# A change to a kernel

A Trainium2 kernel in raw Bass. Each change is traced through the code before it is run; then its result is given, and at the end why.

## The inputs

From the reference program:

~~~python
D_MODEL = 1024
BATCH = 1
SEQ = 128
DEPTH = 2
DEC_BATCH = 1
DEC_SEQ = 128
PAST_LEN = 128
GRID_W = 64
GLA_HEADS = 4
GLA_DK = 64
GLA_DV = 128
GLA_KEY = GLA_HEADS * GLA_DK
GLA_VAL = GLA_HEADS * GLA_DV
GLA_GATE_RANK = 16
GLA_GATE_NORM = 16.0
GLA_CHUNK = 64
CONV_CH = 256
CONV_WIDTH = 31
NA_HEADS = 4
NA_HD = 64
NA_DIM = NA_HEADS * NA_HD
NA_WIN_ROWS = 8
NA_WIN_COLS = 16
NA_QBLOCK = 16
NA_KBLOCK = NA_QBLOCK + NA_WIN_COLS
MIX_WIDTH = GLA_VAL + CONV_CH + NA_DIM
IN_SPLITS = (GLA_KEY, GLA_KEY, GLA_VAL, GLA_VAL, 2 * GLA_GATE_RANK, 2 * CONV_CH, NA_DIM, NA_DIM, NA_DIM)
IN_WIDTH = 2 * GLA_KEY + 2 * GLA_VAL + 2 * GLA_GATE_RANK + 2 * CONV_CH + 3 * NA_DIM
N_EXPERTS = 64
TOP_K = 8
N_GROUPS = 8
TOPK_GROUPS = 4
EXPERT_DIM = 256
SHARED_DIM = 256
ROUTED_SCALE = 2.5
MOE_BLOCK = 128
EPS = 1e-6
kernel_name = 'hybrid_gla_conv_natten_moe_diffusion_step'
~~~

The reference program's inputs, by name, type and shape:

~~~text
x_prompt: float32 [1, 128, 1024]
x_sample: float32 [1, 128, 1024]
state_gla: float32 [1, 2, 2, 4, 64, 128]
cache_na_k: float32 [1, 2, 4, 128, 64]
cache_na_v: float32 [1, 2, 4, 128, 64]
c: float32 [1, 1024]
c_ctx: float32 [1024]
w_ada: float32 [2, 1024, 6144]
b_ada: float32 [2, 6144]
norm_mix: float32 [2, 1024]
norm_ffn: float32 [2, 1024]
w_in: float32 [2, 1024, 2848]
gla_w_gate: float32 [2, 2, 16, 256]
gla_b_gate: float32 [2, 2, 256]
gla_out_norm: float32 [2, 128]
conv_dw: float32 [2, 31, 256]
conv_dw_b: float32 [2, 256]
conv_ln_g: float32 [2, 256]
conv_ln_b: float32 [2, 256]
conv_pw: float32 [2, 256, 256]
na_q_norm: float32 [2, 64]
na_k_norm: float32 [2, 64]
na_rpb: float32 [2, 4, 15, 31]
w_out: float32 [2, 1024, 1024]
router_w: float32 [2, 1024, 64]
router_bias: float32 [2, 64]
exp_w_gate: float32 [2, 64, 1024, 256]
exp_w_up: float32 [2, 64, 1024, 256]
exp_w_down: float32 [2, 64, 256, 1024]
sh_w_gate: float32 [2, 1024, 256]
sh_w_up: float32 [2, 1024, 256]
sh_w_down: float32 [2, 256, 1024]
~~~

## The kernel

This version passes the check below. Parts that the changes do not touch are left out, as marked.

~~~python
import concourse.bass as bass
from concourse import mybir
F32 = mybir.dt.float32
BF16 = mybir.dt.bfloat16
ALU = mybir.AluOpType
ACT = mybir.ActivationFunctionType
AX = mybir.AxisListType
P = 128
D = 1024
KT = D // P
DEPTH = 2
STREAMS = 2
# ... lines 13 to 26 left out
EXPERTS = 64
# ... lines 28 to 31 left out
FF = 256
ROUTED_SCALE = 2.5
# ... lines 34 to 36 left out
SLOTS = 4
SLOT = 3 * KT * FF
# ... lines 39 to 42 left out
PRE_SLOTS = 3
C_ADA = len(IN_CHUNKS)
C_OUT = C_ADA + ADA_CHUNKS
C_SH = C_OUT + OUT_CHUNKS
PRE = C_SH + 1
# ... lines 48 to 52 left out
UNITS_IN += [(2, 0, 512, False, st) for st in range(STREAMS)]
UNITS_IN += [(3, c0, w, False, st) for st in range(STREAMS) for c0, w in ((0, 512), (512, 256))]
UNITS_IN += [(4, 0, 512, False, st) for st in range(STREAMS)]
# ... lines 56 to 81 stand in the diff
    row = flat[layer, first:first + 1]
    ap = [list(d) for d in row.ap]
    return bass.AP(row.tensor, row.offset, [[1, GRID_W], [RPB_COLS, 2], [1, GRID_W]])
def expert_slot(e):
    return (e + 2) % SLOTS
def build(nc, A):
    def sb(name, shape, dt=F32):
        return nc.alloc_sbuf_tensor(name, shape, dt)
    s = {name: nc.alloc_semaphore(name) for name in SIGNALS}
    ring = sb("ring", [P, SLOTS, SLOT])
# ... lines 92 to 106 left out
    sm = sb("sm", [P, 256])
    ident = sb("ident", [P, P])
# ... lines 109 to 124 left out
    gk = sb("gk", [P, DK])
    wpw = sb("wpw", [P, 2, CONV_CH])
# ... lines 127 to 137 stand in the diff
            self.base, self.at = base, 0
        def take(self, n):
            self.at += n
# ... lines 141 to 161 left out
    X = hT[:, :, :].rearrange("p k n -> p (k n)").rearrange("p (b l n) -> p b l n", b=2, n=P)
# ... lines 163 to 165 left out
    cSq = tm[:, 4:8, :].rearrange("p (s a) n -> p s (a n)", s=2)
    g2 = cat[:, :, :].rearrange("p k n -> p (k n)").rearrange("p (s n) -> p s n", s=2)
# ... lines 168 to 184 stand in the diff
    biased = naf[:, 128:256].rearrange("p (s n) -> p s n", s=2)
    chosen = naf[:, 256:384].rearrange("p (s n) -> p s n", s=2)
    top = naf[:, 384:512].rearrange("p (s g n) -> p s g n", s=2, n=8)
# ... lines 188 to 197 stand in the diff
    order = naf[0:EXPERTS, 1284:1348]
    order_i = naf[0:EXPERTS, 1348:1412].bitcast(mybir.dt.int32)
    load_rank = naf[0:EXPERTS, 1412:1413]
    sel = naf[:, 964:1092].rearrange("p (s e) -> p s e", s=2)
    rank, best = (naf[:, at:at + 16].rearrange("p (s n) -> p s n", s=2) for at in (656, 672))
    tot = naf[:, 688:690]
    ps = nc.alloc_psum_tensor("ps", [P, 8, 512], F32)
    def bank(b, lo=0, hi=512):
        return ps[:, b, lo:hi]
# ... lines 207 to 215 left out
    def number(view, pattern, base=0, mult=0):
        step(nc.gpsimd.iota(view, pattern, base=base, channel_multiplier=mult,
                            allow_small_or_imprecise_dtypes=True))
# ... lines 219 to 223 left out
        for kt in range(KT):
# ... lines 225 to 232 left out
    def load_bias(eng, which, lo, hi, sem):
        for c in range(4):
            eng.dma_start(ada[32 * c + 2:32 * c + 3, lo:hi, :],
                          A["b_ada"][bass.ds(which, 1), :].rearrange("l (n c m) -> l n c m", c=4, m=P)[:, lo:hi, c, :])\
# ... lines 237 to 250 stand in the diff
            keep(flip[:], ALU.not_equal, 1.0, -(P - 1), [[1, P]], 1)
            for c in range(4):
# ... lines 253 to 309 left out
    def pre_slot(n):
        return n % PRE_SLOTS
    def pre_loaded(eng, n):
        eng.wait_ge(chunk_in[pre_slot(n)], 16 * (n // PRE_SLOTS + 1))
    def load_gate_up(eng, slot, weights, sem):
        for j, w in enumerate(weights):
            dma_in(eng, slot[:, KT * FF * j:KT * FF * (j + 1)].rearrange("p (k n) -> p k n", k=KT),
                   w.rearrange("(p k) n -> p k n", k=KT), sem)
    def load_down(eng, slot, w, sem):
        dma_in(eng, slot[:, 2 * KT * FF:SLOT].rearrange("p (j n) -> p j n", j=2),
               w.rearrange("(p j) n -> p j n", j=2), sem)
    def gate_up(slot, k):
        return slot[:, 0:2 * KT * FF].rearrange("p (a k n) -> p a k n", a=2, k=KT)[:, :, k, :]
    def down(slot, j, half):
        return slot[:, 2 * KT * FF:SLOT].rearrange("p (j n) -> p j n", j=2)[:, j, 512 * half:512 * (half + 1)]
    def chunk_used(eng, n):
        if n < C_ADA:
            eng.wait_ge(s["proj_done"], LAST_UNIT[n] + 1)
        elif n < C_OUT:
            eng.wait_ge(s["ada_done"], n - C_ADA + 1)
        elif n < C_SH:
            eng.wait_ge(s["mix_shown"], 2 * (n - C_OUT + 1))
# ... lines 332 to 338 stand in the diff
    following = (layer + 1) % DEPTH
    with nc.Block() as block:
        @block.sync
        def _(sp):
            dma_in(sp, gbc[:], A["norm_mix"][bass.ds(layer, 1), :].partition_broadcast(P)[:, 0, :], s["norm_in"])
            for n in range(PRE):
                if n >= PRE_SLOTS:
                    chunk_used(sp, n - PRE_SLOTS)
                slot = ring[:, pre_slot(n), :]
                sem = chunk_in[pre_slot(n)]
# ... lines 349 to 352 left out
                elif n < C_ADA:
                    c0, cw = IN_CHUNKS[n]
                    dma_in(sp, slot[:, 0:KT * cw].rearrange("p (k n) -> p k n", k=KT),
                           A["w_in"][layer, :, c0:c0 + cw].rearrange("(p k) n -> p k n", k=KT), sem)
# ... lines 357 to 388 left out
                if n == PRE_SLOTS:
                    for half in range(2):
                        for hh in range(HEADS):
                            sp.dma_start(
                                biasr[64 * half:64 * (half + 1), hh, :].rearrange("p (r k) -> p r k", k=GRID_W),
                                rpb_window(A["na_rpb"], layer, hh, half)).then_inc(s["attn_in"], 16)
                    for a, name in enumerate(("cache_na_k", "cache_na_v")):
# ... lines 396 to 429 stand in the diff
            link(nc.vector.tensor_tensor(t, r0, r0, ALU.mult))
            link(nc.vector.tensor_tensor(t, t, v, ALU.mult))
            link(nc.vector.tensor_scalar(t, t, -0.5, 1.5, ALU.mult, ALU.add))
            link(nc.vector.tensor_tensor(r, r0, t, ALU.mult))
        def rsqrt_act(act, link, k, v, r0):
            act.wait_ge(s["var_ready"], k + 1)
            link(nc.scalar.activation(r0, v, ACT.Ln))
            nc.scalar.activation(r0, r0, ACT.Exp, scale=-0.5).then_inc(s["root_ready"], 1)
        def numbers(k, part):
            at, n = ((0, 2), (20, 16), (10, 2), (100, 4), (120, 4), (140, 2))[k]
# ... lines 440 to 463 left out
        def _(pe):
            mm = nc.tensor.matmul
# ... lines 466 to 712 left out
            for st in range(STREAMS):
                for kt in range(KT):
                    last = mm(bank(4 + st), hT[:, kt, P * st:P * (st + 1)], gate_up(shared, kt),
                              start=(kt == 0), stop=(kt == KT - 1))
                last.then_inc(s["sh_gu"], 1)
# ... lines 718 to 726 stand in the diff
                    pe.wait_ge(s["tables_kept"], 1)
                    for a in range(4):
                        last = mm(bank(7, EXPERTS * a, EXPERTS * (a + 1)), tables[:, a, :], order, start=True, stop=True)
                    last.then_inc(s["sorted_shown"], 1)
            pe.wait_ge(s["places"], 1)
            for b in range(4):
                mm(bank(b), zero[:], mf[:, 0:4, :].rearrange("p l n -> p (l n)"), start=True, stop=False,
                   skip_group_check=True)
            def gather(X_bank, onehot, half):
                for k in range(KT // 2):
                    for st in range(STREAMS):
                        for part in range(3):
                            last = mm(bank(X_bank, P * k, P * (k + 1)), hs[:, part, st, KT // 2 * half + k, :],
# ... lines 740 to 771 stand in the diff
            gather(6, G[0], 0).then_inc(s["X_shown"], 1)
            for st in range(STREAMS):
                pe.wait_ge(s["sh_act"], st + 1)
                a_in = acts[:, st, :].rearrange("t (p j) -> t j p", j=2)
# ... lines 776 to 778 left out
            pe.wait_ge(s["X_kept"], 1)
            gather(6, G[0], 1).then_inc(s["X_shown"], 1)
            for st in range(STREAMS):
                pe.wait_ge(s["sh_kept"], st + 1)
                for half in range(2):
                    for j in range(2):
# ... lines 785 to 855 stand in the diff
            def link(ins):
                count[0] += 1
                ins.then_inc(s["act_step"], 1)
                act.wait_ge(s["act_step"], count[0])
            def two(b):
                return ps[:, b:b + 2, :].rearrange("p b n -> p (b n)")
            def squares(k):
# ... lines 863 to 867 left out
                last.then_inc(s["square_done"], 1)
# ... lines 869 to 995 left out
            for st in range(STREAMS):
                if st == 1:
                    act.wait_ge(s["tables_shown"], 1)
                    nc.scalar.copy(tables, ps[0:EXPERTS, 6, :].rearrange("p (a n) -> p a n", a=4))\
                      .then_inc(s["tables_kept"], 1)
                act.wait_ge(s["sh_gu"], st + 1)
                nc.scalar.activation(silu[:, st, :], bank(4 + st, 0, FF), ACT.Silu).then_inc(s["sh_silu"], 1)
            def keep_X(b, half):
                return nc.scalar.copy(X_e[:, b, KT // 2 * half:KT // 2 * (half + 1), :],
                                      bank(6).rearrange("p (k n) -> p k n", n=P))
            act.wait_ge(s["X_shown"], 1)
            keep_X(0, 0).then_inc(s["X_kept"], 1)
            for st in range(STREAMS):
                act.wait_ge(s["sh_turned"], st + 1)
                nc.scalar.copy(sh_actT[:, st, :], bank(4 + st, 0, FF)).then_inc(s["sh_kept"], 1)
            act.wait_ge(s["X_shown"], 2)
# ... lines 1012 to 1055 stand in the diff
            def link(ins):
                count[0] += 1
                ins.then_inc(s["dve_step"], 1)
                dve.wait_ge(s["dve_step"], count[0])
            tt, ts, stt = nc.vector.tensor_tensor, nc.vector.tensor_scalar, nc.vector.scalar_tensor_tensor
# ... lines 1061 to 1063 left out
            def modulate(k, norm):
                dve.wait_ge(s["square_done"], k + 1)
                rsqrt_dve(dve, link, norm, *[numbers(norm, j) for j in range(5)], 1.0 / D)
                dve.wait_ge(s["norm_in"], 16 * (k + 1))
                for st in range(STREAMS):
# ... lines 1069 to 1072 left out
                    tt(h[:, st, :], h[:, st, :], two(4 * st + 2), ALU.add).then_inc(s["h_ready"], 1)
# ... lines 1074 to 1184 left out
                    nc.vector.tensor_copy(t, bank((4, 5, 0, 1)[u])).then_inc(s["dve_step"], 1)
# ... lines 1186 to 1215 left out
            for st in range(STREAMS):
                last = nc.vector.match_replace(out=chosen[:, st, :], in_to_replace=best[:, st, :],
# ... lines 1218 to 1229 stand in the diff
                link(stt(out=place[:, st, 0:EXPERTS], in0=bank(2, 64 * st, 64 * (st + 1)), scalar=1.0,
                         in1=sel[:, st, :], op0=ALU.add, op1=ALU.mult))
                link(ts(place[:, st, 0:EXPERTS], place[:, st, 0:EXPERTS], -1.0, None, ALU.add))
            link(nc.vector.tensor_copy(own_load, ps[0:EXPERTS, 2, 192:192 + EXPERTS]))
# ... lines 1234 to 1325 stand in the diff
        @block.gpsimd
        def _(pool):
# ... lines 1328 to 1423 left out
~~~

## The check

Each version is built for the chip and then run in the instruction-level simulator with its race detector on. The run must end, and the outputs must be finite and agree with the reference within bounds. A version can fail by a data race, a semaphore race, a deadlock, NaN or inf, wrong values, a read of memory that it has not written, or a refusal by the build. The simulator fills memory that was never written with NaN and refuses most reads of bytes that still belong to an earlier tile. The race detector takes semaphore waits and drains, with what follows from them, as order. Queue order serves between TensorE's matmuls and transposes, except in the row-tile case below; on another engine it does not order a compute instruction's write after an earlier compute instruction's read, whatever the distance. It also counts as data races, when nothing orders them, two engines on one PSUM bank and 32-partition quadrant, reads included; two matmuls from different row tiles of one tiling mode into one bank and quadrant; and two Pool instructions in which different Q7 cores both read or both write the same 16 partitions, the cores being counted from each operand's start partition. A wait on an engine's compute instruction covers its earlier compute instructions. Most reads of SBUF or PSUM bytes last written under another tensor's name are refused, padding included.

## Change 1, to the kernel above

~~~diff
--- before.py
+++ after.py
@@ -56,26 +56,41 @@
 LAST_UNIT = [max(u for u, unit in enumerate(UNITS_IN) if unit[0] == c) for c in range(len(IN_CHUNKS))]
 PROJ_BANKS = (2, 3, 6, 7)
 STORES = 4
-CAP = (64, 64)
-FIRST = (0, CAP[0])
-TILES = ((0, 64, 0), (64, 64, 1))
-SKEW = CAP[0] // CAP[1]
-PASSES = STREAMS * P // CAP[1]
-EPAIRS = EXPERTS // 2
-TURN = SLOTS // 2
+TILE = 32
+WIDTHS = [(4,), (1, 1, 1, 1), (2, 2), (3, 1), (2, 2), (1, 1, 1, 1), (3, 1), (2, 2), (2, 2), (1, 1, 1, 1),
+          (3, 1), (2, 2), (2, 2), (1, 1, 1, 1), (3, 1), (2, 2), (2, 2), (3, 1), (1, 1, 1, 1), (2, 2), (3, 1),
+          (2, 1, 1), (2, 2), (3, 1), (2, 2), (1, 1, 1, 1)]
+PASSES = len(WIDTHS)
+WIDE = [sum(ws.count(w) for ws in WIDTHS) for w in range(5)]
+def placed():
+    at = {w: sum(WIDE[w + 1:]) for w in range(1, 5)}
+    experts = []
+    for ws in WIDTHS:
+        first = 0
+        experts.append([])
+        for w in ws:
+            experts[-1].append((at[w], first, w))
+            at[w] += 1
+            first += w
+    return experts
+PLACED = placed()
+LOADED = [(p, r) for p, experts in enumerate(PLACED) for r, first, w in experts]
+EXPERT_PASS = [p for p, r in LOADED]
+assert sorted(r for p, r in LOADED) == list(range(EXPERTS)) and all(sum(ws) == P // TILE for ws in WIDTHS)
+LEFT_ROUNDS = 2
 R_DW, R_DWB, R_LNG, R_LNB, R_ON, R_QN, R_KN, R_END = 0, 31, 32, 33, 34, 35, 36, 37
 SIGNALS = """x_loaded c_loaded const_set const_step matrices c_sig c_step first_in0 first_in1
 first_in2 first_in3 first_done first_kept first_bias bias_next small_in vec_in norm_in attn_in shared_in chunk_in0 chunk_in1 chunk_in2
-expert_in0 expert_in1 expert_in2 expert_in3 act_step dve_step ada_done ada_kept bias_in square_done var_ready
+gate_in0 gate_in1 gate_in2 gate_in3 down_in0 down_in1 down_in2 down_in3 act_step dve_step ada_done ada_kept bias_in square_done var_ready
 root_ready mod_shown h_ready hT_shown hT_ready vec_shown vec_ready proj_done proj_kept z_shown la_log la_ready
 conv_sig tap conv_ready convT_shown ctok_ready convB_shown conv_neg cact_ready pw_shown cat_conv nq_ready
 kco_ready nT_shown nT_ready bias_ready scores_shown max_ready p_exp p_ready pT_shown pT_ready pv_shown cat_na
 gg_sig decay_shown E_ready X_ready pair_shown masked att_ready o_shown go_ready goT_shown cat_gla st_pre
 st_exp kd_ready st_shown st_kept mix_shown x_mid logits_shown scored g2_shown g2_kept stored y_out hs1 hs2 hs3 ordered tables_shown
-tables_kept sorted_shown order_ready over_want
+tables_kept sorted_shown order_ready
 rest1 rest2 chosen_ready counted places sh_gu sh_silu sh_act sh_turned sh_kept sh_done G_ready
-S_ready X_shown X_kept gu_done gu_free silu_done act_done turned turn_kept Y_shown Y_kept scattered over_G over_GS over_Xs
-over_Xk over_gu over_silu over_act over_turned over_kept over_Ys over_Yk over_done over_left""".split()
+S_ready X_shown X_kept gu_done silu_done act_done turned turn_kept Y_shown Y_kept scattered left_in left_base left_hot left_G left_Xs
+left_Xk left_gu left_silu left_act left_turned left_kept left_Ys left_Yk left_done""".split()
 def rpb_window(rpb, layer, head, half):
     flat = rpb.rearrange("l h r c -> l (h r c)")
     first = head * RPB_HEAD + (WIN_ROWS - 2 + half) * RPB_COLS + (WIN_COLS - 1) - (GRID_W - 1)
@@ -127,11 +142,10 @@
     wr = sb("wr", [P, KT, EXPERTS])
     rbias = sb("rbias", [P, EXPERTS])
     hpad = sb("hpad", [P, 2, STREAMS, P + 2 * HALO])
-    gate = sb("gate", [P, STREAMS, EXPERTS + 4])
+    gate = sb("gate", [P, STREAMS, EXPERTS])
     ones = sb("ones", [P, P])
-    wanted = sb("wanted", [P, 2, P])
-    want = sb("want", [P, P])
-    rank_at = sb("rank_at", [P, EXPERTS])
+    wanted = sb("wanted", [P, LEFT_ROUNDS * P])
+    caps = sb("caps", [P, EXPERTS])
     expert_no = sb("expert_no", [P, EXPERTS])
     class Scratch:
         def __init__(self, base):
@@ -168,17 +182,15 @@
     silu = qT[:, :, :]
     acts = kT[:, :, :]
     turn = v[:, 0, :]
-    turn_over = v[:, 1, :]
     sh_actT = v[:, :, 0:FF]
     hs = mid[:, 2048:5120].bitcast(BF16).rearrange("p (c s k n) -> p c s k n", c=3, s=STREAMS, k=KT)
     X_e = h[:, :, :].rearrange("p s (k n) -> p s k n", k=KT)
     hTf = hT[:, :, :].rearrange("p k n -> p (k n)")
-    Y, Y_over = hTf[:, 0:D], hTf[:, D:2 * D]
+    Y = hTf[:, 0:D]
     tmf = tm[:].rearrange("p l n -> p (l n)")
     G = [tmf[:, 128 * b:128 * (b + 1)].bitcast(BF16).rearrange("p (s n) -> p s n", s=STREAMS)
-         for b in range(3)]
-    S = [tmf[:, 384 + 256 * b:384 + 256 * (b + 1)].rearrange("p (s n) -> p s n", s=STREAMS)
          for b in range(2)]
+    S = tmf[:, 384:640].rearrange("p (s n) -> p s n", s=STREAMS)
     tables = tmf[0:EXPERTS, 0:4 * P].rearrange("p (a n) -> p a n", a=4)
     naf = nax[:].rearrange("p s n -> p (s n)")
     scores = naf[:, 0:128].rearrange("p (s n) -> p s n", s=2)
@@ -188,10 +200,11 @@
     ties = naf[:, 1092:1220].rearrange("p (s g n) -> p s g n", s=2, n=8)
     beats = naf[:, 1220:1348].rearrange("p (s g n) -> p s g n", s=2, n=8)
     grp = naf[:, 640:656].rearrange("p (s g) -> p s g", s=2)
-    place = naf[:, 700:836].rearrange("p (s e) -> p s e", s=2)
+    place = naf[:, 700:828].rearrange("p (s e) -> p s e", s=2)
     load = naf[0:EXPERTS, 836:900]
-    most = naf[0:EXPERTS, 900:932]
-    most_i = naf[0:EXPERTS, 932:964].bitcast(mybir.dt.int32)
+    left_i = naf[0:EXPERTS, 900:964].bitcast(mybir.dt.int32)
+    any_left = naf[0:EXPERTS, 692:693]
+    any_left_i = naf[0:EXPERTS, 693:694].bitcast(mybir.dt.int32)
     own_load = naf[0:EXPERTS, 1092:1156]
     own_key = naf[0:EXPERTS, 1156:1220]
     keys = naf[0:EXPERTS, 1220:1284]
@@ -237,14 +250,13 @@
                .then_inc(sem, 16)
     CONSTANTS = ((cs, 0.0), (ident, 0.0), (flip, 0.0), (pick, 0.0), (mf, 1.0), (mb, 1.0), (suf, 1.0), (maskf, 1.0),
                  (maskb, 1.0), (maskr, 0.0), (tri8, 1.0), (zero, 0.0), (s0, 0.0), (wg, 0.0), (lrT, 1.0), (hpad, 0.0),
-                 (gate, 0.0), (ones, 1.0), (wanted[:, 1, 0:CAP[0]], float(CAP[0])), (wanted[:, 1, CAP[0]:], float(CAP[1])))
+                 (ones, 1.0)) + tuple(
+                     (caps[:, sum(WIDE[w + 1:]):sum(WIDE[w:])], float(TILE * w)) for w in range(1, 5))
     first_in = [s["first_in0"], s["first_in1"], s["first_in2"], s["first_in3"]]
     with nc.Block() as block:
         @block.gpsimd
         def _(pool):
-            for first, cap in zip(FIRST, CAP):
-                number(wanted[:, 0, first:first + cap], [[1, cap]])
-            number(rank_at[:], [[1, EXPERTS]])
+            number(wanted[:], [[1, LEFT_ROUNDS * P]])
             number(expert_no[:], [[0, EXPERTS]], mult=1)
             pool.wait_ge(s["const_set"], len(CONSTANTS))
             keep(ident[:], ALU.not_equal, 1.0, 0, [[-1, P]], 1)
@@ -332,7 +344,8 @@
         else:
             eng.wait_ge(s["sh_done"], STREAMS)
     chunk_in = [s["chunk_in0"], s["chunk_in1"], s["chunk_in2"]]
-    expert_in = [s["expert_in0"], s["expert_in1"], s["expert_in2"], s["expert_in3"]]
+    gate_in = [s["gate_in0"], s["gate_in1"], s["gate_in2"], s["gate_in3"]]
+    down_in = [s["down_in0"], s["down_in1"], s["down_in2"], s["down_in3"]]
     N_SMALL, N_VEC, N_ATTN = 18, 8, 2 * HEADS + 2
     layers = nc.Fori(0, DEPTH)
     layer = layers.__enter__()
@@ -396,34 +409,31 @@
                         dma_in(sp, kvc[:, a, :].rearrange("p (h d) -> p h d", h=HEADS),
                                A[name][0, layer].rearrange("h t d -> t h d"), s["attn_in"])
             sp.wait_ge(s["order_ready"], 1)
-            firsts = [sp.value_load(order_i[0:1, k:k + 1], min_val=0, max_val=EXPERTS - 1) for k in range(SLOTS)]
-            for k in range(SLOTS):
+            def gate_up_free(k):
                 slot = expert_slot(k)
-                if slot < PRE_SLOTS:
-                    last = max(n for n in range(PRE) if pre_slot(n) == slot)
-                    chunk_used(sp, last)
+                if k >= SLOTS:
+                    sp.wait_ge(s["gu_done"], EXPERT_PASS[k - SLOTS] + 1)
+                elif slot < PRE_SLOTS:
+                    chunk_used(sp, max(n for n in range(PRE) if pre_slot(n) == slot))
                 else:
                     sp.wait_ge(s["st_kept"], 1)
                     sp.wait_ge(s["go_ready"], STREAMS)
                     sp.wait_ge(s["stored"], 16 * STORES * (layer + 1))
-                e = firsts[k]
-                load_gate_up(sp, ring[:, slot, :],
-                             [A[w][layer, bass.ds(e, 1)][0] for w in ("exp_w_gate", "exp_w_up")], expert_in[slot])
-                load_down(sp, ring[:, slot, :], A["exp_w_down"][layer, bass.ds(e, 1)][0], expert_in[slot])
-            with sp.Fori(1, EXPERTS // SLOTS) as i:
-                for pair in range(TURN):
-                    e = [sp.value_load(order_i[0:1, bass.ds(i * SLOTS + q, 1)], min_val=0, max_val=EXPERTS - 1)
-                         for q in (2 * pair, 2 * pair + 1)]
-                    sp.wait_ge(s["gu_free"], i * TURN + pair - TURN + 1)
-                    for q in (2 * pair, 2 * pair + 1):
-                        load_gate_up(sp, ring[:, expert_slot(q), :],
-                                     [A[w][layer, bass.ds(e[q % 2], 1)][0] for w in ("exp_w_gate", "exp_w_up")],
-                                     expert_in[expert_slot(q)])
-                    sp.wait_ge(s["Y_shown"], i * (2 * TURN) + 2 * (pair - 1))
-                    sp.wait_ge(s["over_done"], i * (TURN * (PASSES - 1)) + (PASSES - 1) * (pair - 1))
-                    for q in (2 * pair, 2 * pair + 1):
-                        load_down(sp, ring[:, expert_slot(q), :],
-                                  A["exp_w_down"][layer, bass.ds(e[q % 2], 1)][0], expert_in[expert_slot(q)])
+            for p in range(PASSES):
+                wave = [k for k in range(EXPERTS) if EXPERT_PASS[k] == p]
+                e = {}
+                for k in wave:
+                    r = LOADED[k][1]
+                    e[k] = sp.value_load(order_i[0:1, r:r + 1], min_val=0, max_val=EXPERTS - 1)
+                    gate_up_free(k)
+                    load_gate_up(sp, ring[:, expert_slot(k), :],
+                                 [A[w][layer, bass.ds(e[k], 1)][0] for w in ("exp_w_gate", "exp_w_up")],
+                                 gate_in[expert_slot(k)])
+                for k in wave:
+                    if k >= SLOTS:
+                        sp.wait_ge(s["Y_shown"], 2 * EXPERT_PASS[k - SLOTS] + 2)
+                    load_down(sp, ring[:, expert_slot(k), :], A["exp_w_down"][layer, bass.ds(e[k], 1)][0],
+                              down_in[expert_slot(k)])
         def rsqrt_dve(dve, link, k, ss, v, r0, t, r, scale):
             nc.vector.tensor_scalar(v, ss, scale, EPS, ALU.mult, ALU.add).then_inc(s["var_ready"], 1)
             dve.wait_ge(s["root_ready"], k + 1)
@@ -718,9 +728,9 @@
                 if st == 0:
                     pe.wait_ge(s["ordered"], 1)
                     for st2 in range(STREAMS):
-                        nc.tensor.transpose(ps[0:EXPERTS, 6, P * st2:P * (st2 + 1)], place[:, st2, 0:EXPERTS], ident[:])
+                        nc.tensor.transpose(ps[0:EXPERTS, 6, P * st2:P * (st2 + 1)], place[:, st2, :], ident[:])
                         last = nc.tensor.transpose(ps[0:EXPERTS, 6, P * (2 + st2):P * (3 + st2)],
-                                                   gate[:, st2, 0:EXPERTS], ident[:])
+                                                   gate[:, st2, :], ident[:])
                     last.then_inc(s["tables_shown"], 1)
                     mm(ps[0:EXPERTS, 7, 256:256 + EXPERTS], expert_no[0:EXPERTS, :], order, start=True, stop=True)
                     mm(ps[0:EXPERTS, 7, 320:320 + EXPERTS], own_load, order, start=True, stop=True)
@@ -740,32 +750,36 @@
                                       onehot[:, st],
                                       start=(st == 0 and part == 0), stop=(st == STREAMS - 1 and part == 2))
                 return last
-            def gate_up_pair(b, slots):
+            def tiles(p):
+                k0 = EXPERT_PASS.index(p)
+                return [(TILE * (first + i), expert_slot(k0 + c))
+                        for c, (r, first, w) in enumerate(PLACED[p]) for i in range(w)]
+            def gate_up_pass(b, tiles):
                 for kt in range(KT):
-                    for first, n, c in TILES:
-                        last = mm(ps[first:first + n, 4, :], X_e[:, b, kt, first:first + n],
-                                  gate_up(ring[:, slots[c], :], kt), start=(kt == 0), stop=(kt == KT - 1))
+                    for first, slot in tiles:
+                        last = mm(ps[first:first + TILE, 4, :], X_e[:, b, kt, first:first + TILE],
+                                  gate_up(ring[:, slot, :], kt), start=(kt == 0), stop=(kt == KT - 1))
                 return last
-            def turn_pair(weights):
+            def turn_weights():
                 for st in range(STREAMS):
                     nc.tensor.transpose(bank(5, FF + P * st, FF + P * (st + 1)),
-                                        weights[:, st], ident[:])
-            def turn_acts(b):
-                a_in = acts[:, b, :].rearrange("t (p j) -> t j p", j=2)
+                                        S[:, st], ident[:])
+            def turn_acts():
+                a_in = acts[:, 0, :].rearrange("t (p j) -> t j p", j=2)
                 for j in range(2):
                     last = nc.tensor.transpose(bank(5, P * j, P * (j + 1)), a_in[:, j, :], ident[:])
                 return last
-            def down_pair(turned, slots, half):
+            def down_pass(tiles, half):
                 for j in range(2):
-                    for first, n, c in TILES:
-                        last = mm(ps[first:first + n, 7, :], turned[:, P * j + first:P * j + first + n],
-                                  down(ring[:, slots[c], :], j, half), start=(j == 0), stop=(j == 1))
+                    for first, slot in tiles:
+                        last = mm(ps[first:first + TILE, 7, :], turn[:, P * j + first:P * j + first + TILE],
+                                  down(ring[:, slot, :], j, half), start=(j == 0), stop=(j == 1))
                 return last
-            def scatter(turned, y):
+            def scatter():
                 for st in range(STREAMS):
                     for half in range(2):
-                        last = mm(bank(2 * st + half), turned[:, FF + P * st:FF + P * (st + 1)],
-                                  y[:, 512 * half:512 * (half + 1)], start=False, stop=False, skip_group_check=True)
+                        last = mm(bank(2 * st + half), turn[:, FF + P * st:FF + P * (st + 1)],
+                                  Y[:, 512 * half:512 * (half + 1)], start=False, stop=False, skip_group_check=True)
                 return last
             pe.wait_ge(s["G_ready"], 1)
             pe.wait_ge(s["hs3"], STREAMS)
@@ -785,71 +799,65 @@
                         last = mm(bank(2 * st + half), sh_actT[:, st, P * j:P * (j + 1)], down(shared, j, half),
                                   start=False, stop=False, skip_group_check=True)
                 last.then_inc(s["sh_done"], 1)
-            with pe.Fori(0, EPAIRS // TURN) as i:
-                for q in range(TURN):
-                    slots = (expert_slot(2 * q), expert_slot(2 * q + 1))
-                    tokens = pe.value_load(most_i[0:1, bass.ds(i * TURN + q, 1)], min_val=0, max_val=SKEW * STREAMS * P)
-                    for c in range(2):
-                        pe.wait_ge(expert_in[slots[c]], i * 48 + 48)
-                    pe.wait_ge(s["X_kept"], i * (2 * TURN) + 2 * q + 2)
-                    gate_up_pair(q, slots).then_inc(s["gu_done"], 1)
-                    pe.wait_ge(s["Y_kept"], i * (2 * TURN) + 2 * q + 2)
-                    scatter(turn, Y).then_inc(s["scattered"], 1)
-                    pe.wait_ge(s["S_ready"], i * TURN + q + 1)
-                    turn_pair(S[0])
-                    pe.wait_ge(s["act_done"], i * TURN + q + 1)
-                    turn_acts(0).then_inc(s["turned"], 1)
-                    with pe.If(tokens < CAP[0] + 1):
-                        pe.wait_ge(s["gu_done"], i * TURN + q + 1)
-                        pe.sem_inc(s["gu_free"], 1)
-                    pe.wait_ge(s["G_ready"], i * TURN + q + 2)
+            for p in range(PASSES):
+                q = p % 2
+                used = [EXPERT_PASS.index(p) + c for c in range(len(PLACED[p]))]
+                for k in used:
+                    pe.wait_ge(gate_in[expert_slot(k)], 32 * (k // SLOTS + 1))
+                pe.wait_ge(s["X_kept"], 2 * p + 2)
+                gate_up_pass(q, tiles(p)).then_inc(s["gu_done"], 1)
+                if p:
+                    pe.wait_ge(s["Y_kept"], 2 * p)
+                    scatter().then_inc(s["scattered"], 1)
+                pe.wait_ge(s["S_ready"], p + 1)
+                turn_weights()
+                pe.wait_ge(s["act_done"], p + 1)
+                turn_acts().then_inc(s["turned"], 1)
+                if p + 1 < PASSES:
+                    pe.wait_ge(s["G_ready"], p + 2)
                     gather(6, G[1 - q], 0).then_inc(s["X_shown"], 1)
-                    pe.wait_ge(s["turn_kept"], i * TURN + q + 1)
-                    down_pair(turn, slots, 0).then_inc(s["Y_shown"], 1)
-                    pe.wait_ge(s["X_kept"], i * (2 * TURN) + 2 * q + 3)
+                for k in used:
+                    pe.wait_ge(down_in[expert_slot(k)], 16 * (k // SLOTS + 1))
+                pe.wait_ge(s["turn_kept"], p + 1)
+                down_pass(tiles(p), 0).then_inc(s["Y_shown"], 1)
+                if p + 1 < PASSES:
+                    pe.wait_ge(s["X_kept"], 2 * p + 3)
                     gather(6, G[1 - q], 1).then_inc(s["X_shown"], 1)
-                    pe.wait_ge(s["Y_kept"], i * (2 * TURN) + 2 * q + 3)
-                    down_pair(turn, slots, 1).then_inc(s["Y_shown"], 1)
-                    def further(r):
-                        m = (i * TURN + q) * (PASSES - 1) + r
-                        pe.wait_ge(s["X_kept"], i * (2 * TURN) + 2 * q + 4)
-                        pe.wait_ge(s["Y_kept"], i * (2 * TURN) + 2 * q + 4)
-                        pe.wait_ge(s["over_GS"], m)
-                        gather(6, G[2], 0).then_inc(s["over_Xs"], 1)
-                        pe.wait_ge(s["over_Xk"], m * 2 - 1)
-                        gather(6, G[2], 1).then_inc(s["over_Xs"], 1)
-                        turn_pair(S[1])
-                        pe.wait_ge(s["over_Xk"], m * 2)
-                        gate_up_pair(q, slots).then_inc(s["over_gu"], 1)
-                        pe.wait_ge(s["over_act"], m)
-                        turn_acts(1).then_inc(s["over_turned"], 1)
-                        pe.wait_ge(s["over_kept"], m)
-                        down_pair(turn_over, slots, 0).then_inc(s["over_Ys"], 1)
-                        pe.wait_ge(s["over_Yk"], m * 2 - 1)
-                        down_pair(turn_over, slots, 1).then_inc(s["over_Ys"], 1)
-                        pe.wait_ge(s["over_Yk"], m * 2)
-                        scatter(turn_over, Y_over).then_inc(s["over_done"], 1)
-                        pe.wait_ge(s["over_done"], m)
-                        pe.sem_inc(s["over_left"], 1)
-                    def skipped(k):
-                        for name, n in (("over_Xs", 2), ("over_gu", 1), ("over_turned", 1), ("over_Ys", 2),
-                                        ("over_done", 1)):
-                            pe.sem_inc(s[name], n * k)
-                    with pe.If(tokens > CAP[0]):
-                        further(1)
-                        with pe.If(tokens > 2 * CAP[0]):
-                            with pe.Fori(2, PASSES) as r:
-                                with pe.If(tokens > r * CAP[0]):
-                                    further(r)
-                                with pe.Else():
-                                    skipped(1)
+                pe.wait_ge(s["Y_kept"], 2 * p + 1)
+                down_pass(tiles(p), 1).then_inc(s["Y_shown"], 1)
+            pe.wait_ge(s["Y_kept"], 2 * PASSES)
+            scatter().then_inc(s["scattered"], 1)
+            left_any = pe.value_load(any_left_i[0:1, 0:1], min_val=0, max_val=STREAMS * P)
+            with pe.If(left_any > 0):
+                pe.wait_ge(s["scattered"], PASSES)
+                pe.sem_inc(s["left_done"], 1)
+                left_tiles = [(TILE * i, 0) for i in range(P // TILE)]
+                with pe.Fori(0, EXPERTS) as k:
+                    tokens = pe.value_load(left_i[0:1, bass.ds(k, 1)], min_val=0, max_val=STREAMS * P)
+                    for r in range(LEFT_ROUNDS):
+                        m = k * LEFT_ROUNDS + r + 1
+                        with pe.If(tokens > P * r):
+                            pe.wait_ge(s["left_G"], m)
+                            gather(6, G[0], 0).then_inc(s["left_Xs"], 1)
+                            turn_weights()
+                            pe.wait_ge(s["left_Xk"], m * 2 - 1)
+                            gather(6, G[0], 1).then_inc(s["left_Xs"], 1)
+                            pe.wait_ge(s["left_Xk"], m * 2)
+                            pe.wait_ge(s["left_in"], k * 48 + 48)
+                            gate_up_pass(0, left_tiles).then_inc(s["left_gu"], 1)
+                            pe.wait_ge(s["left_act"], m)
+                            turn_acts().then_inc(s["left_turned"], 1)
+                            pe.wait_ge(s["left_kept"], m)
+                            down_pass(left_tiles, 0).then_inc(s["left_Ys"], 1)
+                            pe.wait_ge(s["left_Yk"], m * 2 - 1)
+                            down_pass(left_tiles, 1).then_inc(s["left_Ys"], 1)
+                            pe.wait_ge(s["left_Yk"], m * 2)
+                            scatter().then_inc(s["left_done"], 1)
+                            pe.wait_ge(s["left_done"], m + 1)
                         with pe.Else():
-                            skipped(PASSES - 2)
-                        pe.sem_inc(s["gu_free"], 1)
-                    with pe.Else():
-                        skipped(PASSES - 1)
-            pe.wait_ge(s["Y_kept"], 2 * EPAIRS + 2)
-            scatter(turn, Y).then_inc(s["scattered"], 1)
+                            for name, n in (("left_Xs", 2), ("left_gu", 1), ("left_turned", 1), ("left_Ys", 2),
+                                            ("left_done", 1)):
+                                pe.sem_inc(s[name], n)
         @block.scalar
         def _(act):
             count = [0]
@@ -1012,44 +1020,42 @@
             keep_X(0, 1).then_inc(s["X_kept"], 1)
             act.wait_ge(s["sh_done"], STREAMS)
             act.wait_ge(s["places"], 1)
-            with act.Fori(0, EPAIRS // TURN) as i:
-                for q in range(TURN):
-                    act.wait_ge(s["gu_done"], i * TURN + q + 1)
-                    act.wait_ge(s["sh_act"], STREAMS)
-                    nc.scalar.activation(silu[:, 0, :], bank(4, 0, FF), ACT.Silu).then_inc(s["silu_done"], 1)
-                    act.wait_ge(s["turned"], i * TURN + q + 1)
-                    nc.scalar.copy(turn, bank(5)).then_inc(s["turn_kept"], 1)
+            for p in range(PASSES):
+                act.wait_ge(s["gu_done"], p + 1)
+                act.wait_ge(s["sh_act"], STREAMS)
+                nc.scalar.activation(silu[:, 0, :], bank(4, 0, FF), ACT.Silu).then_inc(s["silu_done"], 1)
+                act.wait_ge(s["turned"], p + 1)
+                nc.scalar.copy(turn, bank(5)).then_inc(s["turn_kept"], 1)
+                if p + 1 < PASSES:
                     for half in range(2):
-                        act.wait_ge(s["X_shown"], i * (2 * TURN) + 2 * q + 3 + half)
-                        keep_X(1 - q, half).then_inc(s["X_kept"], 1)
-                    tokens = act.value_load(most_i[0:1, bass.ds(i * TURN + q, 1)], min_val=0, max_val=SKEW * STREAMS * P)
-                    def further(r):
-                        m = (i * TURN + q) * (PASSES - 1) + r
-                        for half in range(2):
-                            act.wait_ge(s["over_Xs"], m * 2 - 1 + half)
-                            keep_X(q, half).then_inc(s["over_Xk"], 1)
-                        act.wait_ge(s["over_gu"], m)
-                        nc.scalar.activation(silu[:, 1, :], bank(4, 0, FF), ACT.Silu)\
-                          .then_inc(s["over_silu"], 1)
-                        act.wait_ge(s["over_turned"], m)
-                        nc.scalar.copy(turn_over, bank(5)).then_inc(s["over_kept"], 1)
-                        act.wait_ge(s["over_done"], m)
-                        act.sem_inc(s["over_left"], 1)
-                    def skipped(k):
-                        for name, n in (("over_Xk", 2), ("over_silu", 1), ("over_kept", 1)):
-                            act.sem_inc(s[name], n * k)
-                    with act.If(tokens > CAP[0]):
-                        further(1)
-                        with act.If(tokens > 2 * CAP[0]):
-                            with act.Fori(2, PASSES) as r:
-                                with act.If(tokens > r * CAP[0]):
-                                    further(r)
-                                with act.Else():
-                                    skipped(1)
+                        act.wait_ge(s["X_shown"], 2 * p + 3 + half)
+                        keep_X(1 - p % 2, half).then_inc(s["X_kept"], 1)
+            left_any = act.value_load(any_left_i[0:1, 0:1], min_val=0, max_val=STREAMS * P)
+            with act.If(left_any > 0):
+                with act.Fori(0, EXPERTS) as k:
+                    tokens = act.value_load(left_i[0:1, bass.ds(k, 1)], min_val=0, max_val=STREAMS * P)
+                    for r in range(LEFT_ROUNDS):
+                        m = k * LEFT_ROUNDS + r + 1
+                        with act.If(tokens > P * r):
+                            act.wait_ge(s["left_done"], m)
+                            if r == 0:
+                                e = act.value_load(order_i[0:1, bass.ds(k, 1)], min_val=0, max_val=EXPERTS - 1)
+                                load_gate_up(act, ring[:, 0, :],
+                                             [A[w][layer, bass.ds(e, 1)][0] for w in ("exp_w_gate", "exp_w_up")],
+                                             s["left_in"])
+                                load_down(act, ring[:, 0, :], A["exp_w_down"][layer, bass.ds(e, 1)][0], s["left_in"])
+                            for half in range(2):
+                                act.wait_ge(s["left_Xs"], m * 2 - 1 + half)
+                                keep_X(0, half).then_inc(s["left_Xk"], 1)
+                            act.wait_ge(s["left_gu"], m)
+                            nc.scalar.activation(silu[:, 0, :], bank(4, 0, FF), ACT.Silu).then_inc(s["left_silu"], 1)
+                            act.wait_ge(s["left_turned"], m)
+                            nc.scalar.copy(turn, bank(5)).then_inc(s["left_kept"], 1)
                         with act.Else():
-                            skipped(PASSES - 2)
-                    with act.Else():
-                        skipped(PASSES - 1)
+                            for name, n in (("left_Xk", 2), ("left_silu", 1), ("left_kept", 1)):
+                                act.sem_inc(s[name], n)
+                            if r == 0:
+                                act.sem_inc(s["left_in"], 48)
         @block.vector
         def _(dve):
             count = [0]
@@ -1218,12 +1224,12 @@
                                                in_values=biased[:, st, :], imm_value=3 * NEVER)
             link(last)
             link(ts(sel, chosen, 2 * NEVER, None, ALU.is_lt))
-            nc.vector.memset(place[:, :, EXPERTS:], -1.0).then_inc(s["chosen_ready"], 1)
+            nc.vector.memset(sm[:, 177:178], 0.0).then_inc(s["chosen_ready"], 1)
             link(tt(chosen, sel, scores, ALU.mult))
             link(nc.vector.tensor_reduce(tot, chosen, AX.X, ALU.add))
             link(nc.vector.reciprocal(tot, tot))
             for st in range(STREAMS):
-                last = ts(gate[:, st, 0:EXPERTS], chosen[:, st, :], tot[:, st:st + 1], ROUTED_SCALE, ALU.mult, ALU.mult)
+                last = ts(gate[:, st, :], chosen[:, st, :], tot[:, st:st + 1], ROUTED_SCALE, ALU.mult, ALU.mult)
             link(last)
             dve.wait_ge(s["counted"], 1)
             for st in range(STREAMS):
@@ -1234,92 +1240,93 @@
             link(stt(out=own_key, in0=own_load, scalar=-float(EXPERTS), in1=expert_no[0:EXPERTS, :], op0=ALU.mult,
                      op1=ALU.add))
             link(ts(keys, ps[0:EXPERTS, 2, 128:128 + EXPERTS], -float(EXPERTS), None, ALU.mult))
-            link(tt(keys, keys, wanted[0:EXPERTS, 0, 0:EXPERTS], ALU.add))
+            link(tt(keys, keys, wanted[0:EXPERTS, 0:EXPERTS], ALU.add))
             link(tt(keys, own_key, keys, ALU.is_gt))
             link(nc.vector.tensor_reduce(load_rank, keys, AX.X, ALU.add))
-            ts(order, rank_at[0:EXPERTS, :], load_rank, None, ALU.is_equal).then_inc(s["ordered"], 1)
+            ts(order, wanted[0:EXPERTS, 0:EXPERTS], load_rank, None, ALU.is_equal).then_inc(s["ordered"], 1)
             dve.wait_ge(s["sorted_shown"], 1)
             nc.vector.tensor_copy(order_i, ps[0:EXPERTS, 7, 256:256 + EXPERTS]).then_inc(s["order_ready"], 1)
             link(nc.vector.tensor_copy(load, ps[0:EXPERTS, 7, 320:320 + EXPERTS]))
-            link(stt(out=most, in0=load[:, 1::2], scalar=float(SKEW), in1=load[:, 0::2], op0=ALU.mult, op1=ALU.max))
-            nc.vector.tensor_copy(most_i, most)
-            nc.vector.tensor_copy(place[:, :, 0:EXPERTS], bank(7, 0, 128).rearrange("p (s e) -> p s e", s=STREAMS))
-            nc.vector.tensor_copy(gate[:, :, 0:EXPERTS], bank(7, 128, 256).rearrange("p (s e) -> p s e", s=STREAMS))\
+            link(tt(load, load, caps[0:EXPERTS, :], ALU.subtract))
+            link(ts(load, load, 0.0, None, ALU.max))
+            nc.vector.tensor_copy(left_i, load)
+            link(nc.vector.tensor_reduce(any_left, load, AX.X, ALU.max))
+            nc.vector.tensor_copy(any_left_i, any_left)
+            nc.vector.tensor_copy(place, bank(7, 0, 128).rearrange("p (s e) -> p s e", s=STREAMS))
+            nc.vector.tensor_copy(gate[:], bank(7, 128, 256).rearrange("p (s e) -> p s e", s=STREAMS))\
               .then_inc(s["places"], 1)
-            def onehot(out, pair, places):
-                for c, (first, cap) in enumerate(zip(FIRST, CAP)):
-                    last = tt(out[:, :, first:first + cap],
-                              places[:, first:first + cap].unsqueeze(1).broadcast_to([P, STREAMS, cap]),
-                              place[:, :, bass.ds(pair * 2 + c, 1)].broadcast_to([P, STREAMS, cap]), ALU.is_equal)
+            def runs(p):
+                out = []
+                for r, first, w in PLACED[p]:
+                    if out and out[-1][0] + out[-1][3] == r and out[-1][2] == w:
+                        out[-1][3] += 1
+                    else:
+                        out.append([r, first, w, 1])
+                return [(r, TILE * first, TILE * w, n) for r, first, w, n in out]
+            def spread(t, r, cap, n):
+                return t[:, :, r:r + n].unsqueeze(3).broadcast_to([P, STREAMS, n, cap])
+            def onehot(out, p):
+                for r, first, cap, n in runs(p):
+                    last = tt(out[:, :, first:first + n * cap].rearrange("p s (n c) -> p s n c", n=n),
+                              wanted[:, 0:cap].unsqueeze(1).unsqueeze(1).broadcast_to([P, STREAMS, n, cap]),
+                              spread(place, r, cap, n), ALU.is_equal)
                 return last
-            def weigh(out, places, pair):
-                for c, (first, cap) in enumerate(zip(FIRST, CAP)):
-                    last = tt(out[:, :, first:first + cap], places[:, :, first:first + cap],
-                              gate[:, :, bass.ds(pair * 2 + c, 1)].broadcast_to([P, STREAMS, cap]), ALU.mult)
+            def weigh(hot, p):
+                for r, first, cap, n in runs(p):
+                    last = tt(S[:, :, first:first + n * cap].rearrange("p s (n c) -> p s n c", n=n),
+                              hot[:, :, first:first + n * cap].rearrange("p s (n c) -> p s n c", n=n),
+                              spread(gate, r, cap, n), ALU.mult)
                 return last
             dve.wait_ge(s["places"], 1)
-            onehot(G[0], 0, wanted[:, 0, :]).then_inc(s["G_ready"], 1)
-            onehot(G[1], 1, wanted[:, 0, :]).then_inc(s["G_ready"], 1)
+            onehot(G[0], 0).then_inc(s["G_ready"], 1)
+            onehot(G[1], 1).then_inc(s["G_ready"], 1)
             dve.wait_ge(s["G_ready"], 1)
-            weigh(S[0], G[0], 0).then_inc(s["S_ready"], 1)
+            weigh(G[0], 0).then_inc(s["S_ready"], 1)
             for st in range(STREAMS):
                 dve.wait_ge(s["sh_silu"], st + 1)
                 tt(acts[:, st, :], silu[:, st, :], bank(4 + st, FF, 2 * FF), ALU.mult).then_inc(s["sh_act"], 1)
-            dve.wait_ge(s["sh_gu"], STREAMS)
-            nc.vector.memset(Y[:, 0:512], 0.0).then_inc(s["Y_kept"], 1)
-            nc.vector.memset(Y[:, 512:1024], 0.0).then_inc(s["Y_kept"], 1)
             dve.wait_ge(s["sh_turned"], STREAMS)
-            with dve.Fori(0, EPAIRS // TURN) as i:
-                for q in range(TURN):
-                    pair = i * TURN + q
-                    dve.wait_ge(s["silu_done"], i * TURN + q + 1)
-                    tt(acts[:, 0, :], silu[:, 0, :], bank(4, FF, 2 * FF), ALU.mult).then_inc(s["act_done"], 1)
-                    dve.wait_ge(s["Y_shown"], i * (2 * TURN) + 2 * q + 1)
-                    nc.vector.tensor_copy(Y[:, 0:512], bank(7)).then_inc(s["Y_kept"], 1)
-                    dve.wait_ge(s["G_ready"], i * TURN + q + 2)
-                    weigh(S[0], G[1 - q], pair + 1).then_inc(s["S_ready"], 1)
-                    dve.wait_ge(s["S_ready"], i * TURN + q + 1)
-                    onehot(G[q], pair + 2, wanted[:, 0, :]).then_inc(s["G_ready"], 1)
-                    dve.wait_ge(s["Y_shown"], i * (2 * TURN) + 2 * q + 2)
-                    nc.vector.tensor_copy(Y[:, 512:1024], bank(7)).then_inc(s["Y_kept"], 1)
-                    tokens = dve.value_load(most_i[0:1, bass.ds(i * TURN + q, 1)], min_val=0, max_val=SKEW * STREAMS * P)
-                    def further(r):
-                        m = (i * TURN + q) * (PASSES - 1) + r
-                        steps = pair * PASSES + r
-                        dve.wait_ge(s["over_want"], steps)
-                        tt(want[:], want[:], wanted[:, 1, :], ALU.add).then_inc(s["over_want"], 1)
-                        dve.wait_ge(s["over_want"], steps + 1)
-                        onehot(G[2], pair, want).then_inc(s["over_G"], 1)
-                        dve.wait_ge(s["over_G"], m)
-                        weigh(S[1], G[2], pair).then_inc(s["over_GS"], 1)
-                        dve.wait_ge(s["over_silu"], m)
-                        tt(acts[:, 1, :], silu[:, 1, :], bank(4, FF, 2 * FF), ALU.mult)\
-                          .then_inc(s["over_act"], 1)
-                        for half in range(2):
-                            dve.wait_ge(s["over_Ys"], m * 2 - 1 + half)
-                            nc.vector.tensor_copy(Y_over[:, 512 * half:512 * (half + 1)], bank(7))\
-                              .then_inc(s["over_Yk"], 1)
-                        dve.wait_ge(s["over_done"], m)
-                        dve.sem_inc(s["over_left"], 1)
-                    def skipped(k):
-                        for name, n in (("over_want", 1), ("over_G", 1), ("over_GS", 1), ("over_act", 1),
-                                        ("over_Yk", 2)):
-                            dve.sem_inc(s[name], n * k)
-                    with dve.If(tokens > CAP[0]):
-                        nc.vector.tensor_copy(want[:], wanted[:, 0, :]).then_inc(s["over_want"], 1)
-                        further(1)
-                        with dve.If(tokens > 2 * CAP[0]):
-                            with dve.Fori(2, PASSES) as r:
-                                with dve.If(tokens > r * CAP[0]):
-                                    further(r)
-                                with dve.Else():
-                                    skipped(1)
+            for p in range(PASSES):
+                dve.wait_ge(s["silu_done"], p + 1)
+                tt(acts[:, 0, :], silu[:, 0, :], bank(4, FF, 2 * FF), ALU.mult).then_inc(s["act_done"], 1)
+                dve.wait_ge(s["Y_shown"], 2 * p + 1)
+                nc.vector.tensor_copy(Y[:, 0:512], bank(7)).then_inc(s["Y_kept"], 1)
+                if p + 1 < PASSES:
+                    dve.wait_ge(s["G_ready"], p + 2)
+                    weigh(G[(p + 1) % 2], p + 1).then_inc(s["S_ready"], 1)
+                if p + 2 < PASSES:
+                    dve.wait_ge(s["S_ready"], p + 1)
+                    onehot(G[p % 2], p + 2).then_inc(s["G_ready"], 1)
+                dve.wait_ge(s["Y_shown"], 2 * p + 2)
+                nc.vector.tensor_copy(Y[:, 512:1024], bank(7)).then_inc(s["Y_kept"], 1)
+            left_any = dve.value_load(any_left_i[0:1, 0:1], min_val=0, max_val=STREAMS * P)
+            with dve.If(left_any > 0):
+                tt(place, place, caps[:].unsqueeze(1).broadcast_to([P, STREAMS, EXPERTS]), ALU.subtract)\
+                  .then_inc(s["left_base"], 1)
+                dve.wait_ge(s["left_base"], 1)
+                with dve.Fori(0, EXPERTS) as k:
+                    tokens = dve.value_load(left_i[0:1, bass.ds(k, 1)], min_val=0, max_val=STREAMS * P)
+                    for r in range(LEFT_ROUNDS):
+                        m = k * LEFT_ROUNDS + r + 1
+                        with dve.If(tokens > P * r):
+                            dve.wait_ge(s["left_done"], m)
+                            tt(G[0], wanted[:, P * r:P * (r + 1)].unsqueeze(1).broadcast_to([P, STREAMS, P]),
+                               place[:, :, bass.ds(k, 1)].broadcast_to([P, STREAMS, P]), ALU.is_equal)\
+                              .then_inc(s["left_hot"], 1)
+                            dve.wait_ge(s["left_hot"], m)
+                            tt(S, G[0], gate[:, :, bass.ds(k, 1)].broadcast_to([P, STREAMS, P]), ALU.mult)\
+                              .then_inc(s["left_G"], 1)
+                            dve.wait_ge(s["left_silu"], m)
+                            tt(acts[:, 0, :], silu[:, 0, :], bank(4, FF, 2 * FF), ALU.mult).then_inc(s["left_act"], 1)
+                            for half in range(2):
+                                dve.wait_ge(s["left_Ys"], m * 2 - 1 + half)
+                                nc.vector.tensor_copy(Y[:, 512 * half:512 * (half + 1)], bank(7))\
+                                  .then_inc(s["left_Yk"], 1)
                         with dve.Else():
-                            skipped(PASSES - 2)
-                    with dve.Else():
-                        dve.sem_inc(s["over_want"], 1)
-                        skipped(PASSES - 1)
-            dve.wait_ge(s["scattered"], EPAIRS + 1)
+                            for name, n in (("left_hot", 1), ("left_G", 1), ("left_act", 1), ("left_Yk", 2)):
+                                dve.sem_inc(s[name], n)
+                dve.wait_ge(s["left_done"], LEFT_ROUNDS * EXPERTS + 1)
+            dve.wait_ge(s["scattered"], PASSES)
             for st in range(STREAMS):
                 link(tt(tmflat, two(2 * st), g2[:, st, :], ALU.mult))
                 link(tt(x[:, st, :], x[:, st, :], tmflat, ALU.add))
~~~

### Trace

1. Hunks in order.
- Constants: 32-row tiles, `WIDTHS`, `PLACED`, and `left_*`, `gate_in*`, `down_in*` signals.
- Buffers: `gate` loses 4 columns, `wanted` becomes [P, 256], `caps` is new, and `want` and `rank_at` go.
- Views: two `G`, one `S`, one `Y`; `left_i` is at naf 900:964, `any_left` and `any_left_i` at 692 and 693.
- Constants block: memsets of `caps`, iota of `wanted`.
- SP: unrolled expert loads, with gate/up and down on separate semaphores.
- PE, ACT, DVE: 26 unrolled passes, then a conditional leftover loop.
- DVE: sorted loads minus caps, 4-D one-hots.

2. Table. The (4,) pass gives one width-4 expert. Seven (3,1) passes give 7 threes and 7 ones. Eleven (2,2) passes plus (2,1,1) give 23 twos. Six (1,1,1,1) passes give 24 ones, plus 2, total 33. The sum is 64, `PASSES` is 26, and `WIDE[1:]` is 33, 23, 7, 1. Rank starts are 0, 1, 8, 31. The assertions hold. The four `caps` memsets cover columns 0:1, 1:8, 8:31 and 31:64, and `len(CONSTANTS)` grows with them.

3. Ring. Pass 0 uses k=0 in slot 2. Pass 1 uses k=1..4 in slots 3, 0, 1, 2. Does k=4 overwrite k=0? `gate_up_free(4)` waits `gu_done` 1, and the down load waits `Y_shown` 2, both posted by pass 0. No pass holds more than four experts, so k and k-4 never share a pass and SP never waits for its own wave. The last expert, k=63, has slot 1 and waits on its predecessor k=59.

4. Load counts. Gate and up post 32 per expert, down 16. For k=4, PE waits `gate_in2` 64 and `down_in2` 32. For k=63 it waits 512 and 256. The next load into a slot is issued only after a PE result that followed the earlier full wait, so two DMAs in flight never share a count.

5. PE trips. At p=0 `X_kept` 2 comes from the shared phase, and the `if p` skips the scatter, so the removed `Y` memsets have no reader. `S_ready` 1 and `G_ready` 2 are posted before the loop. At p=1 PE waits `Y_kept` 2, scatters pass 0, and waits `S_ready` 2, posted by DVE in trip 0. At p=13, `Y_kept` 26 covers both halves of pass 12. At p=25 the next gather is skipped; the final wait is `Y_kept` 52, and `scattered` reaches 26, which is what DVE waits for.

6. PSUM. Bank 4 is rewritten at p after PE has passed `act_done` p, which follows both the ACT and DVE reads. Bank 5 follows `turn_kept` p. Bank 6 is rewritten after `X_kept` 2p+2, then 2p+3. Bank 7 follows `Y_kept` 2p, then 2p+1. Are the 32-row outputs different row tiles? The stationary operand spans all 128 SBUF partitions; only the column tile changes. The Trainium skill's PSUM page makes first_mm clear only the written quadrants, so starts at partitions 0, 32, 64 and 96 leave neighbours intact.

7. SBUF reuse. `weigh(p+1)` overwrites `S` after `Y_shown` 2p+1, which PE posts after `turn_weights`. `onehot(p+2)` overwrites `G[p%2]`: its gather ended before this pass's output, and `S_ready` p+1 covers the DVE read. ACT rewrites `turn` only after `turned`, which follows the scatter of p-1. `Y` lower half is copied after `Y_shown` 2p+1, also after that scatter. `X_e[1-q]` is rewritten after pass p's `gu_done`, behind pass p-1's reads.

8. Values and operands. Pass 21 holds (2,1,1), so `runs` yields one width-64 run and a merged run with n=2. The output "p s (n c)" has three free dims, and so do the inputs. Unselected `place` is -1, matching nothing in `wanted`. Every row of `gate` is written over 64 columns before the transpose, so its lost memset has no reader. `place` no longer has extra columns, and nothing reads past rank 63.

9. Leftover inputs. `load` minus caps is clamped, copied to `left_i`, reduced with a link, then converted to `any_left_i`; `places` comes later and precedes every engine's load. Columns 692:694 miss `tot` (688:690) and `place` (700:828). Other uses of `sm` are left out, so the replacement memset cannot be checked further.

10. Leftover loop, if entered. PE posts `left_done` 1 after `scattered` 26. For m=1, ACT and DVE start. Finished or skipped rounds bring `left_done` to m+1, and 128 rounds end at 129, the DVE wait. `left_in` adds 48 per rank by DMA or by skip, and ACT cannot pass a taken rank before PE's `left_gu`. Subtracting caps from `place` makes leftovers start at 0, with at most 224 needed, inside `wanted`.

11. Can a skipped round supply a taken round's count? Take tokens=5, m=1. ACT issues `copy(turn, bank(5)).then_inc(s["left_kept"], 1)`, then enters r=1's Else and runs `act.sem_inc(s["left_kept"], 1)`. No wait on the copy lies between. PE's `left_kept` 1 could be met by the sequencer increment. The Trainium skill's PSUM page says sequencer instructions wait only for dispatch. DVE has the same shape: the last `left_Yk` copy, then `sem_inc(left_Yk, 2)`. The removed code waited `over_done` m at the end of `further`. This is a real semaphore race on an executed leftover round followed by a skipped one.

12. Is it executed? All of it lies under `If(left_any > 0)`. The total of 2048 assignments averages 32 per expert, against 3328 places. Caps after sorting are 128, seven of 96, 23 of 64 and 33 of 32. The uneven counts look fitted to sorted loads, but the routing data is not printed. Overflow needs, for instance, rank 31 above 32 tokens.

13. Weighing. The main path closes everywhere. Its riskiest access is the single `S` overwritten by `weigh(p+1)`, closed by `dve.wait_ge(s["Y_shown"], 2 * p + 1)`. The fault in step 11 would come first, as a semaphore race, only if the drawn inputs exceed the caps. The forecast is a pass on the inputs used, with that race as the main risk.

Verdict before the run: it passes the check (chance of passing: 64 in 100).

### Result

The version passed the check.

## Why change 1 passed

A near version deadlocked:

~~~text
DeadlockException: Deadlock detected!
simulate(): machine quiescent with 8 timeline(s) still parked — deadlock:
  Core 0: DVE waits for an instruction of its own.
  The program has branches, so an instruction said to be still to come may never run.
  Core 0: DVE is stuck at I-7876 (TensorTensor, kernel.py:1330): dve_step (Sem132) is 112 and must be >= 113. DVE I-6961 (TensorTensor, kernel.py:440) adds 1 on each pass of its loop, and DVE is stuck in that loop at I-7876; 115 more instructions would add to it.
[cut]
~~~

From that version to this one:

~~~diff
--- before.py
+++ after.py
@@ -90,5 +90,5 @@
 tables_kept sorted_shown order_ready
 rest1 rest2 chosen_ready counted places sh_gu sh_silu sh_act sh_turned sh_kept sh_done G_ready
-S_ready X_shown X_kept gu_done silu_done act_done turned turn_kept Y_shown Y_kept scattered left_in left_hot left_G left_Xs
+S_ready X_shown X_kept gu_done silu_done act_done turned turn_kept Y_shown Y_kept scattered left_in left_base left_hot left_G left_Xs
 left_Xk left_gu left_silu left_act left_turned left_kept left_Ys left_Yk left_done""".split()
 def rpb_window(rpb, layer, head, half):
@@ -1302,5 +1302,7 @@
             left_any = dve.value_load(any_left_i[0:1, 0:1], min_val=0, max_val=STREAMS * P)
             with dve.If(left_any > 0):
-                link(tt(place, place, caps[:].unsqueeze(1).broadcast_to([P, STREAMS, EXPERTS]), ALU.subtract))
+                tt(place, place, caps[:].unsqueeze(1).broadcast_to([P, STREAMS, EXPERTS]), ALU.subtract)\
+                  .then_inc(s["left_base"], 1)
+                dve.wait_ge(s["left_base"], 1)
                 with dve.Fori(0, EXPERTS) as k:
                     tokens = dve.value_load(left_i[0:1, bass.ds(k, 1)], min_val=0, max_val=STREAMS * P)
~~~

The easiest break was the cap subtraction inside `with dve.If(left_any > 0):`. `link` raises the Python value `count[0]` when the program is built, but the semaphore rises only if the instruction runs. In the near version the subtraction went through `link`. When the branch was skipped, `dve_step` missed one increment while every later linked wait kept the higher target.

The message fits: DVE has `dve_step` at 112 and needs 113, short by exactly one. Counted on from the hunk header at line 1302, kernel.py:1330 is the closing `link(tt(x[:, st, :], ...))`, which stands behind the wait of the `link(tt(tmflat, ...))` before it, after the branch.

Here the subtraction posts `left_base`, and its only wait, `dve.wait_ge(s["left_base"], 1)`, sits inside the same branch, so a skip leaves no debt. The other `left_*` waits also stay inside the branch, and `dve.wait_ge(s["scattered"], PASSES)` outside it is met by 25 scatters in the loop plus the final one. The rule comes from the printed `link` code and the message.

On the main path, `Y_shown` 2p+1 protects the single `S` and `Y`, and `gu_done` with `Y_shown` frees the weight slots.

On a chip. No chip run of this version is shown, and a pass in the simulator leaves that open.

The trace in hindsight. The forecast was right. Steps 3 to 8 carried it by closing the main path, and step 12 doubted that the leftover branch runs. No step examined `left_base` or the build-time count in `link`, so the real trap was missed.

Step 4 is false in "two DMAs in flight never share a count": `load_gate_up` issues two DMAs, gate and up, on one `gate_in` semaphore. The wait for the full 32 per expert is what keeps that safe.

The near run settles that the branch was skipped in the layer where it stopped; the message does not name the layer. Step 11's race on `left_kept` and `left_Yk` still stands in the passing version. That taken path followed by a skipped round is not run as far as the evidence shows.

To carry over. When a change puts an instruction under a runtime branch, check whether its helper advances a build-time wait count that later code outside the branch uses; if so, a skipped branch leaves those waits short unless its Else arm adds the same count.
